# A change to a kernel

A Trainium2 kernel in raw Bass. Each change is traced through the code before it is run; then its result is given, and at the end why.

## The inputs

From the reference program:

~~~python
D_MODEL = 1024
BATCH = 1
SEQ = 512
DEPTH = 1
MLA_HEADS = 4
QK_NOPE_DIM = 64
QK_ROPE_DIM = 32
V_HEAD_DIM = 64
Q_RANK = D_MODEL // 4
KV_RANK = D_MODEL // 8
ROPE_BASE = 10000.0
Q_BLOCK = 128
SG_GROUPS = 4
SG_WIDTH = D_MODEL // 4
SG_CHUNK = 128
CONV_WIDTH = D_MODEL // 4
CONV_K = 3
POOL_WINDOWS = (2, 4, 8, 16)
POOL_WIDTH = D_MODEL // 4
POOL_GROUP = POOL_WIDTH // 4
N_BRANCH = 4
D_FF = 4 * D_MODEL
EPS = 1e-6
N_IN = Q_RANK + KV_RANK + QK_ROPE_DIM + 2 * SG_WIDTH + 3 * CONV_WIDTH + POOL_WIDTH + N_BRANCH * D_MODEL
_first_inputs = first_inputs
_narrow_inputs = first_inputs
N_HEADS_ATTN = 8
HEAD_DIM_ATTN = 64
V_DIM_ATTN = 2 * HEAD_DIM_ATTN
ATTN_WIDTH = N_HEADS_ATTN * V_DIM_ATTN
SSM_WIDTH = D_MODEL
SSM_HEADDIM = 64
N_HEADS_SSM = SSM_WIDTH // SSM_HEADDIM
SSM_GROUPS = 4
SSM_HEADS_PER_GROUP = N_HEADS_SSM // SSM_GROUPS
SSM_STATE = 128
CONV_WIDTH_2 = 5
CONV_CH = SSM_WIDTH + 2 * SSM_GROUPS * SSM_STATE
CHUNK = 128
D_MIX = ATTN_WIDTH + SSM_WIDTH
def setup_inputs(seed=0):
    out = dict(first_inputs(seed))
    for name, value in second_inputs(seed + 1).items():
        if name != "x":
            out[name + "_2"] = value
    for name, value in third_inputs(seed + 2).items():
        if name != "x":
            out[name + "_3"] = value
    return out
def setup_inputs(seed=0):
    import zlib
    import numpy as np
    out = dict(_drawn_inputs(seed))
    spreads = {}
    factors = {'cmp_pe_v_3': 4.774, 'ln1_g_3': 2.701, 'moe_b_group_3': 7.665}
    for name, (base, spread) in spreads.items():
        noise = np.random.default_rng([zlib.crc32(name.encode()), seed]).standard_normal(out[name].shape)
        drawn = base * np.exp(spread * noise) if base else spread * noise
        out[name] = __import__('jax').numpy.asarray(drawn.astype(out[name].dtype))
    for name, factor in factors.items():
        out[name] = (out[name] * factor).astype(out[name].dtype)
    return out
~~~

## The kernel

This version passes the check below. Parts that the changes do not touch are left out, as marked.

~~~python
import math
from contextlib import ExitStack
import numpy as np
import concourse.bass as bass
from concourse import mybir
F32 = mybir.dt.float32
I32 = mybir.dt.int32
U32 = mybir.dt.uint32
ALU = mybir.AluOpType
ACT = mybir.ActivationFunctionType
AX = mybir.AxisListType
P = 128
S = 512
D = 1024
NT = S // P
KD = D // P
# ... lines 17 to 21 left out
        self.sem, self.base, self.sent = sem, 0, 0
    def up(self, by=1):
        self.sent += by
        return by
    def at(self, n):
        return self.base + n
# ... lines 28 to 32 left out
        self.banks = [ctx.enter_context(nc.psum_tensor(f"bank{i}", [P, 512], F32)) for i in range(8)]
        self.chunks = []
        self.at = {}
# ... lines 36 to 41 left out
    def sig(self, name):
        if name not in self.signals:
            self.signals[name] = Signal(self.ctx.enter_context(self.nc.semaphore(name)))
        s = self.signals[name]
        s.base = s.sent
        return s
# ... lines 48 to 56 left out
        self.at[key] = len(self.chunks)
# ... lines 58 to 61 left out
        for part in self.chunks[n][1]:
# ... lines 63 to 90 left out
    own = {"v": c.sig("vector_order"), "a": c.sig("scalar_order")}
# ... lines 92 to 142 left out
        at = 0
# ... lines 144 to 166 left out
    squared, mean, root, done = (c.sig(x) for x in ("squares_summed", "mean_ready", "root_ready", "inverse_ready"))
# ... lines 168 to 189 left out
def to_features(c, source, dst, gain=None, width=D):
# ... lines 191 to 208 left out
    scores, peak, exps, flipped, copied, mixed, finished = (c.sig(n) for n in (
        "scores_ready", "peak_ready", "probs_ready", "probs_turned", "turned_copied", "mixed_ready", "output_written"))
# ... lines 211 to 253 left out
                    dve.tensor_scalar(high_of(u - 1), high_of(u - 1), -units[u - 1]["scale"], None,
                                      ALU.mult).then_inc(peak.sem, peak.up())
# ... lines 256 to 303 left out
        for half in range(2):
# ... lines 305 to 311 left out
        for half in range(2):
# ... lines 313 to 354 left out
    stats, mv, sd, shift = layer_norm_numbers(c)
    gain, bias = rows[:, 0, :], rows[:, 1, :]
    filled, got, var, root, scaled, centred, gained, normed, turned, emptied = (c.sig(n) for n in (
        "bank_filled", "rows_loaded_scalar", "variance_ready", "root_ready", "scale_ready", "rows_centred",
        "gain_applied", "normed", "rows_turned", "bank_emptied_by_scalar"))
    order, emptied_v, last_normed = c.sig("vector_order"), c.sig("bank_emptied_by_vector"), c.sig("last_tile_normed")
# ... lines 361 to 462 left out
    gain, work, junk = rows[:, 0, :], rows[:, 1, :], rows[:, 2, :]
    filled, got, squared, mean, root, added, squared2, scale, normed, turned, emptied = (c.sig(n) for n in (
        "bank_filled", "rows_loaded_scalar", "squares_summed", "mean_ready", "root_ready", "term_added",
        "new_squares_summed", "scale_ready", "normed", "rows_turned", "bank_emptied_by_scalar"))
    order, emptied_v = c.sig("vector_order"), c.sig("bank_emptied_by_vector")
# ... lines 468 to 565 left out
    for half in range(2):
# ... lines 567 to 570 left out
    for half in range(2):
# ... lines 572 to 585 left out
def tokens_from(c, key, xT, cols, dsts, empties=None, who=None, last=True):
# ... lines 587 to 623 left out
        self.order, self.opened, self.finished = (c.sig(tag + n) for n in ("vector_order", "gates_open",
                                                                           "scalar_order"))
# ... lines 626 to 631 left out
    def done(self, n, number):
        at = self.AHEAD.index((n, number)) if self.follows and n < 2 else 7 * n + self.ORDER.index(number)
        return self.product.at(at + 1)
# ... lines 635 to 729 left out
        first, (fifth, both, three) = self.first_of(n), self.parts[1:4]
        c12, c21, c22 = self.parts[4:7] if kind == "gated" else dsts[1:4]
        more = n + 1 < len(self.steps)
# ... lines 733 to 907 left out
        half, opening = n // self.per_half, n % self.per_half == 0
# ... lines 909 to 961 left out
        first, fifth, both, three = self.parts
        c11, c12, c21, c22 = token_quarters(self.rows[:, :, half * 512:half * 512 + 512])
        done = 7 * ((half + 1) * self.per_half - 1 - half)
# ... lines 965 to 998 left out
        done = 7 * ((half + 1) * self.per_half - 1 - half)
# ... lines 1000 to 1061 left out
    for half in range(2):
        for k in range(0, total, KD):
            c.plan((name, half, k), w[:, k:min(k + KD, total), half * 512:half * 512 + 512])
def sevens_and_layer_norm(c, name, hidden, gain_row, bias_row, rows, made, eps, follow, before=None,
                          sums=(5, 0), rest=((5, 3072), (5, 3584), (9, 2048), (9, 2560)), route=None,
                          closing=None):
    x, xT = c.x, c.xT
    stats, mv, sd, shift = layer_norm_numbers(c)
    gain, bias = rows[:, 0, :], rows[:, 1, :]
    filled, got, var, root, scaled, centred, gained, normed, turned, emptied = (c.sig(n) for n in (
        "bank_filled", "rows_loaded_scalar", "variance_ready", "root_ready", "scale_ready", "rows_centred",
        "gain_applied", "normed", "rows_turned", "bank_emptied_by_scalar"))
    order, emptied_v, last_normed, used = (c.sig(n) for n in ("vector_order", "bank_emptied_by_vector",
                                                              "last_tile_normed", "tile_added"))
# ... lines 1076 to 1209 left out
    gain, work, junk = rows[:, 0, :], rows[:, 1, :], rows[:, 2, :]
    filled, got, squared, mean, root, added, turned, emptied = (c.sig(n) for n in (
        "bank_filled", "rows_loaded_scalar", "squares_summed", "mean_ready", "root_ready", "term_added", "rows_turned",
        "bank_emptied_by_scalar"))
    order, emptied_v, used = c.sig("vector_order"), c.sig("bank_emptied_by_vector"), c.sig("tile_added")
# ... lines 1215 to 1322 left out
        at = 0
# ... lines 1324 to 1331 left out
    normed, gain = c.region(6, 0, NT, D), c.col["norm_mix_pre"]
    inv, junk = c.small[:, 100:104], c.region(8, 0, D)
    x_loaded = [c.sig(f"x_loaded{i}") for i in range(NT)]
    squared, mean, root, order, scaled, turned, columns_turned, columns_ready, emptied = (c.sig(n) for n in (
        "squares_summed", "mean_ready", "root_ready", "vector_order", "rows_scaled", "rows_turned", "columns_turned",
        "columns_ready", "bank_emptied_by_vector"))
    emptied_a = c.sig("bank_emptied_by_scalar")
    BY_SCALAR = (1, 3, 5)
    banks = [c.banks[n] for n in (0, 1, 2, 3, 4, 5, 7, 6)]
# ... lines 1341 to 1466 left out
    squared, mean, root, angles, sines, scaled, inverted = (c.sig(n) for n in (
        "squares_summed", "mean_ready", "root_ready", "angles_ready", "sines_ready", "rows_scaled", "inverse_ready"))
# ... lines 1469 to 1477 left out
    made_latents, order = c.sig("latents_made"), c.sig("vector_order")
# ... lines 1479 to 1495 left out
        for i, lo, hi, at in parts_of:
# ... lines 1497 to 1572 left out
    for half, b in pairs:
# ... lines 1574 to 1644 left out
    gain = staticmethod(lambda c: c.region(5, 0, 256))
    bias = staticmethod(lambda c: c.region(5, 256, 256))
# ... lines 1647 to 1650 left out
    half = ROPE // 2
# ... lines 1652 to 1685 left out
    half, at = ROPE // 2, QR + KVR
# ... lines 1687 to 1692 left out
    wuq, wukv, gain, bias = parts.wuq(c), parts.wukv(c), parts.gain(c), parts.bias(c)
    ws, bs, wp = parts.mix(c), parts.mix_bias(c), parts.pool_mix(c)
    half, E = ROPE // 2, NOPE + ROPE
# ... lines 1696 to 1700 left out
    stats = c.small[:, 0:24].rearrange("p (i b) -> p i b", i=NT)
    mv = c.small[:, 64:64 + 2 * NT].rearrange("p (i b) -> p i b", i=NT)
# ... lines 1703 to 1866 left out
AH, AHD, AVD = 8, 64, 128
# ... lines 1868 to 1870 left out
SH, SHD, SG, SN = 16, 64, 4, 128
# ... lines 1872 to 1970 left out
def paired_attention(c, qT, kT, v, dist, biased, slopes, negated, probs, mixed, turned, numbers, neg_lam, out):
    scale = AHD ** -0.5
# ... lines 1973 to 1979 left out
    with c.nc.Block() as block:
# ... lines 1981 to 2048 left out
        def _(act):
            for t in range(N + 4):
# ... lines 2051 to 2057 left out
                if u >= 0:
                    h, i = pairs[u]
                    act.wait_ge(added.sem, added.at(u + 1))
                    act.activation(out[:, i, h * AVD:(h + 1) * AVD], c.banks[6 + u % 2][:, 0:AVD], ACT.Copy,
                                   scale=of(inverse, u, 0)).then_inc(finished.sem, finished.up())
                if t < N:
                    for part in range(2):
# ... lines 2065 to 2067 left out
                        act.activation(probs[t % 2][part], negated[t % 2][part], ACT.Exp, bias=of(least, t, part),
                                       scale=-1.0, accum_out=of(total, t, part)).then_inc(exps.sem, exps.up())
# ... lines 2070 to 2073 left out
def group_rms_to_features(c, y, groups, eps, squares, dst, gain, before=None, after=None, aside=None, copies=None,
# ... lines 2075 to 2081 left out
    multiplied, squared, mean, root, normed, turned, order = (c.sig(x) for x in (
# ... lines 2083 to 2096 left out
    with c.nc.Block() as block:
# ... lines 2098 to 2117 left out
        def _(act):
# ... lines 2119 to 2121 left out
            if alone:
                for i in range(NT + 2):
                    if i < NT:
                        act.activation(squares[:, i, :], y[:, i, :], ACT.Square,
                                       accum_out=of(i)).then_inc(squared.sem, squared.up())
                    if i >= 2:
                        act.wait_ge(inverted.sem, inverted.at(i - 1))
                        act.activation(y[:, i - 2, :], y[:, i - 2, :], ACT.Copy,
                                       scale=of(i - 2)).then_inc(normed.sem, normed.up())
# ... lines 2131 to 2192 left out
class HeadNorm:
# ... lines 2194 to 2200 left out
    def squares(self, act):
        for i in range(NT):
            for h in range(self.heads):
                y, inv = self.head(i, h)
                act.activation(self.junk[:, (h % 4) * P:(h % 4 + 1) * P], y, ACT.Square,
                               accum_out=inv).then_inc(self.squared.sem, self.squared.up())
# ... lines 2207 to 2217 left out
    def scale(self, act, i):
# ... lines 2219 to 2236 left out
class GatedNorm:
# ... lines 2238 to 2304 left out
    def act(self, act):
        def copy(i):
            act.wait_ge(self.turned.sem, self.turned.at(2 * i + 2))
            for j in range(4):
                act.activation(self.dst[:, 4 + j, i * P:(i + 1) * P], self.bank[:, j * P:(j + 1) * P], ACT.Copy,
                               scale=self.gain[:, 4 + j:5 + j]).then_inc(self.copied_a.sem, self.copied_a.up())
        width = D // self.groups
        for i in range(NT + 1):
            if i < NT:
                act.wait_ge(self.gated.sem, self.gated.at(i + 1))
                for g in range(self.groups):
                    at = i * self.groups + g
                    act.activation(self.z[:, i, g * width:(g + 1) * width], self.y[:, i, g * width:(g + 1) * width],
                                   ACT.Square, accum_out=self.inv[:, at:at + 1]).then_inc(self.squared.sem,
                                                                                          self.squared.up())
            if i:
                act.wait_ge(self.mean.sem, self.mean.at(i))
                act.activation(self.of(i - 1), self.of(i - 1), ACT.Sqrt).then_inc(self.root.sem, self.root.up())
# ... lines 2323 to 2326 left out
def state_space(c, a, mixT, heads):
# ... lines 2328 to 2341 left out
    def tables(pool):
        part = lambda q: c.ident[:, 32 * q + SH:32 * q + 2 * SH]
        pool.tensor_tensor(dt_rows, part(0), part(1), ALU.add).then_inc(made.sem, made.up())
        for q in (2, 3):
            pool.wait_ge(made.sem, made.sent)
            pool.tensor_tensor(dt_rows, dt_rows, part(q), ALU.add).then_inc(made.sem, made.up())
# ... lines 2348 to 2398 left out
    with nc.Block() as block:
# ... lines 2400 to 2427 left out
        def _(dve):
# ... lines 2429 to 2453 left out
            def sums():
# ... lines 2455 to 2458 left out
                dve.tensor_tensor(t0, tot, acs, ALU.subtract).then_inc(v1.sem, v1.up())
            def weights():
# ... lines 2461 to 2463 left out
                for d in range(2):
                    dve.tensor_tensor(first[:, d], logs[:, 2], logs[:, 1 - d], ALU.subtract).then_inc(order.sem,
# ... lines 2466 to 2469 left out
                dve.tensor_tensor(base, logs[:, 0], first[:, 0], ALU.subtract).then_inc(order.sem, order.up())
# ... lines 2471 to 2481 left out
        def _(act):
            def exponents():
# ... lines 2484 to 2487 left out
                act.activation(t0, t0, ACT.Ln, bias=1.0).then_inc(e2.sem, e2.up())
# ... lines 2489 to 2496 left out
            act.activation(dt_parts, c.banks[4][:, :], ACT.Copy).then_inc(dt_copied.sem, dt_copied.up())
            heads.squares(act)
            for n, aside in enumerate((exponents, None, None, growths, None, None)):
                if 1 <= n <= 4:
                    for j in range(4):
# ... lines 2502 to 2507 left out
                        act.activation(xbc[:, tile, :], raw[:, j, :], ACT.Copy,
                                       scale=c.col["conv_w_2"][:, 32 + tile:33 + tile]).then_inc(weighed_once.sem,
                                                                                                 weighed_once.up())
                sevens.act(act, n)
                if 1 <= n <= 4:
                    for tile in range(4 * n - 4, 4 * n):
                        act.wait_ge(tapped.sem, tapped.at(tile + 1))
                        act.activation(xbc[:, tile, :], xbc[:, tile, :], ACT.Silu,
                                       bias=c.col["conv_b_2"][:, tile:tile + 1]).then_inc(conv.sem, conv.up())
# ... lines 2517 to 2520 left out
                for i in {2: (0,), 3: (1,), 4: (2, 3)}.get(n, ()):
                    heads.scale(act, i)
# ... lines 2523 to 2592 left out
    def decay_group(n, i, g):
# ... lines 2594 to 2603 left out
        def empty(act, bank, order):
            for r in range(4):
                last = act.activation(e[:, r * P:(r + 1) * P], bank[:, r * P:(r + 1) * P], ACT.Exp,
                                      bias=base[:, i, 4 * g + r:4 * g + r + 1])
            if i < NT - 1:
                for d, tile in ((0, i), (1, NT - 1 - i)):
                    for r in range(4):
                        h = 4 * g + r
                        last = act.activation(xdec[d][:, g, r * SHD:(r + 1) * SHD], xs[:, tile, h * SHD:(h + 1) * SHD],
                                              ACT.Copy, scale=wdec[:, d, tile, h:h + 1])
# ... lines 2614 to 2653 left out
    def carried_group(n, i, g):
# ... lines 2655 to 2660 left out
        def empty(act, bank, order):
# ... lines 2662 to 2664 left out
            for k, (d, tile) in enumerate(tiles):
                for r in range(4):
                    h, lo = 4 * g + r, k * 256 + r * SHD
                    last = act.activation(tmp[:, n % 2, lo:lo + SHD], bank[:, lo:lo + SHD], ACT.Copy,
                                          scale=grow[:, d, tile, h:h + 1])
# ... lines 2670 to 2687 left out
    return GatedNorm(c, y, z, SG, EPS2, mixT[:, 8:16, :], c.col["ssm_norm_w_2"])
NH, NHD, NG = 8, 64, 2
# ... lines 2690 to 2694 left out
def plan_third(c, a):
# ... lines 2696 to 2701 left out
    for k in ("xa_wk_3", "w_out_3", "xa_wq_3", "xa_wv_3"):
        if k == "w_out_3":
            plan_rows(c, k, a[k][0], KD)
            continue
# ... lines 2706 to 2713 left out
class Memory:
# ... lines 2715 to 2748 left out
    def copy_first_keys(self, act):
        for made, at, n, bank in ((2, 0, 2, 6), (3, 2, 1, 7)):
            act.wait_ge(self.made.sem, self.made.at(made))
            act.activation(self.kT[:, at:at + n, :],
                           self.c.banks[bank][:, 0:n * MEM].rearrange("p (k t) -> p k t", k=n),
                           ACT.Copy).then_inc(self.copied.sem, self.copied.up())
# ... lines 2755 to 2757 left out
    def copy_last_keys(self, act, banks):
        for n in range(2):
            act.wait_ge(self.made.sem, self.made.at(2 * n + 6))
            at = 4 + 2 * n
            act.activation(self.kT[:, at:at + 2, :], self.c.banks[banks[n]][:, :].rearrange("p (k t) -> p k t", k=2),
                           ACT.Copy).then_inc(self.copied.sem, self.copied.up())
        act.wait_ge(self.copied.sem, self.copied.at(5))
def third_mixers(c, a, down2_hidden, down2_left):
# ... lines 2766 to 2779 left out
    sevens_and_layer_norm(c, "down2", down2_hidden, a["ln2_g_2"][0], a["ln2_b_2"][0], c.region(9, 0, 2, D),
                          c.region(11, 0, NT, D), EPS2, Follower(c, steps, xT, (11, 0), (10, 0), (9, 2048)),
# ... lines 2782 to 2802 left out
    def values_and_gates(i):
        def run(act, bank, order):
            act.activation(vW[:, i, :], bank[:, 0:P], ACT.Copy).then_inc(order.sem, order.up())
# ... lines 2806 to 2839 left out
    sevens_and_layer_norm(c, "w_out_3", mixT, a["ln1_g_3"][0], a["ln1_b_3"][0], c.region(9, 0, 2, D),
                          c.region(7, 0, NT, D), EPS2, Follower(c, steps, xT, (10, 0), (8, 0), (11, 0)),
                          rest=((5, 3072), (5, 3584), (8, 3072), (8, 3584)))
    return cross_attention(c, memory, qT)
def branch_attention(c, qT, keys, values, masks, gates, out):
    scale = NHD ** -0.5
# ... lines 2846 to 2868 left out
    with c.nc.Block() as block:
        @block.tensor
        def _(pe):
            for t in range(N + 3):
# ... lines 2873 to 2893 left out
                if u >= 0:
# ... lines 2895 to 2901 left out
                    for a in range(2):
                        at = (3 * a + b) * NHD
                        cols = slice((j // 2) * NHD, (j // 2 + 1) * NHD)
                        for n, (k, m) in enumerate(tiles(i, b)):
                            value = values[b][:, k // P, cols] if b else values[0][0:m, j // 2, :]
# ... lines 2907 to 2911 left out
        def _(dve):
            for t in range(N + 4):
                if t < N:
# ... lines 2915 to 2917 left out
                    for a in range(2):
# ... lines 2919 to 2921 left out
                        dve.tensor_tensor_reduce(
                            out=negated[t % 2][a][:, 0:n], in0=c.banks[2 * (t % 2) + a][:, 0:n], in1=hidden, scale=-scale,
                            scalar=3e38, op0=ALU.add, op1=ALU.min,
                            accum_out=least_of(t, a)).then_inc(lowest.sem, lowest.up())
# ... lines 2926 to 2949 left out
        def _(act):
            for t in range(N + 2):
# ... lines 2952 to 2954 left out
                if t < N:
                    j, i, b = units[t]
                    n = width(i, b)
                    for a in range(2):
# ... lines 2959 to 2963 left out
                        act.activation(probs[t % 2][a][:, 0:n], negated[t % 2][a][:, 0:n], ACT.Exp, bias=least_of(t, a),
                                       scale=-1.0, accum_out=total_of(t, a)).then_inc(exps.sem, exps.up())
            act.activation(c.small[:, 96:97], c.ones[:, 0:1], ACT.Sqrt).then_inc(rooted.sem, rooted.up())
# ... lines 2967 to 2972 left out
def sparse_attention(c, a, w2, blocks, qT, kS, kW, vS, vW, gates, mixT, memory, gated):
# ... lines 2974 to 3030 left out
    group_rms_to_features(c, out, 1, EPS3, c.region(11, 2048, NT, 512), mixT[:, 0:4, :], c.col["nsa_norm_g_3"],
                          aside=memory.turns, copies=memory.copy_turns, meanwhile=gated.clear_blocks)
class GatedStart:
# ... lines 3034 to 3063 left out
    def keys(self, act, order):
        act.activation(self.c.small[:, 97:98], self.c.ones[:, 0:1], ACT.Gelu_apprx_tanh).then_inc(order.sem, order.up())
        for h in range(HH):
            act.activation(self.hk[:, h, :], self.hk[:, h, :], ACT.Copy,
                           scale=self.one_less[:, h:h + 1]).then_inc(order.sem, order.up())
# ... lines 3069 to 3083 left out
def gated_recurrence(c, hq, hk, hf, hv, hgate, mixT, memory, gated):
# ... lines 3085 to 3103 left out
    gained, state_ready, order, filled, emptied = (c.sig(n) for n in (
# ... lines 3105 to 3107 left out
    with nc.Block() as block:
        @block.tensor
        def _(pe):
            def near_products(bank, k, q):
                for i in range(NT):
                    for h in range(HH):
                        for m in range(4):
                            cols = slice(i * P + 32 * m, i * P + 32 * m + 32)
                            at = (i * HH + h) * 32
                            last = pe.matmul(bank[32 * m:32 * m + 32, at:at + 32], k[:, h, cols], q[:, h, cols],
# ... lines 3118 to 3120 left out
            for v, span in enumerate(spans):
# ... lines 3122 to 3130 left out
                if v < len(small):
                    near_products(near[v + 1], k_of[v], q_of[v])
                    continue
# ... lines 3134 to 3153 left out
            for i in range(NT - 1):
# ... lines 3155 to 3159 left out
                last.then_inc(gained.sem, gained.up())
            pe.wait_ge(spread.sem, spread.at(4 + 3 * NT))
            for i in range(NT):
                if i:
                    pe.wait_ge(state_ready.sem, state_ready.at(i))
                for h in range(HH):
                    cols = slice(h * P, (h + 1) * P)
                    last = pe.matmul(far[i][:, cols], blocks[:, i * HH + h, :], hv[:, i, cols], start=h == 0, stop=i == 0,
                                     skip_group_check=True)
                    if i:
                        last = pe.matmul(far[i][:, cols], q_of[7][:, h, tile(i)], states[:, i - 1, cols], start=False,
# ... lines 3171 to 3173 left out
        def _(dve):
# ... lines 3175 to 3206 left out
            for i in range(NT - 1):
                dve.wait_ge(gained.sem, gained.at(i + 1))
                bank = (near[5], near[2], near[3])[i]
                if i == 0:
                    dve.tensor_copy(states[:, 0, :], bank[:, :]).then_inc(state_ready.sem, state_ready.up())
                    continue
# ... lines 3213 to 3220 left out
        def _(act):
            for v, span in enumerate(spans):
# ... lines 3223 to 3226 left out
                act.activation(halves(q_of[v + 1], span)[:, :, 0, :], halves(q_of[v], span)[:, :, 0, :],
                               ACT.Copy).then_inc(copied.sem, copied.up())
                act.activation(halves(k_of[v + 1], span)[:, :, 1, :], halves(k_of[v], span)[:, :, 1, :],
                               ACT.Copy).then_inc(copied.sem, copied.up())
# ... lines 3231 to 3233 left out
            for m in range(4):
                r = slice(32 * m, 32 * m + 32)
                act.activation(blocks[r, :, r], att[r, :, :], ACT.Copy).then_inc(spread.sem, spread.up())
            act.wait_ge(spanned.sem, spanned.at(LAST))
            for i in range(NT):
                src = far[i][:, :].rearrange("p (h t) -> p h t", h=HH)
                dst = blocks[:, i * HH:(i + 1) * HH, :]
                for r, cols in ((slice(0, 32), slice(32, 64)), (slice(64, 96), slice(96, 128)),
                                (slice(0, 64), slice(64, 128))):
                    act.activation(dst[r, :, cols], src[r, :, cols], ACT.Copy).then_inc(spread.sem, spread.up())
            for i in range(NT):
                act.wait_ge(filled.sem, filled.at(i + 1))
                act.activation(out[:, i, :], far[i][:, :], ACT.Copy).then_inc(emptied.sem, emptied.up())
# ... lines 3247 to 3250 left out
    group_rms_to_features(c, out, HH, EPS3, c.region(11, 0, NT, 512), mixT[:, 4:8, :], c.col["hg_norm_g_3"],
                          after=hgate, aside=lambda pe, i: memory.keys(pe, 4 + i, (4, 5)),
                          copies=lambda act: memory.copy_last_keys(act, (4, 5)))
def cross_attention(c, memory, qT):
# ... lines 3255 to 3266 left out
    for h in range(XH):
        for i in range(NT):
# ... lines 3269 to 3275 left out
            units.append({"keys": MEM, "scale": XD ** -0.5, "score": score, "masks": [],
# ... lines 3277 to 3284 left out
MAX_PAIRS = 32
class Router:
    def __init__(self, c, a, take):
        self.c, self.a = c, a
        self.bias, self.logits, self.scratch = take(40), take(NT, 40), take(NT, NGR)
# ... lines 3290 to 3317 left out
    def prepare(self, pool):
        c, a = self.c, self.a
        made, got = self.made, self.got
        pool.dma_start(self.bias[:, 0:NGR], a["moe_b_group_3"][0].partition_broadcast(P)).then_inc(got.sem, got.up(16))
        pool.dma_start(self.bias[:, 8:40], a["moe_b_expert_3"][0].partition_broadcast(P)).then_inc(got.sem, got.up(16))
# ... lines 3323 to 3325 left out
        pool.memset(self.bias[:, NGR:8], NEG).then_inc(made.sem, made.up())
# ... lines 3327 to 3356 left out
    def reorder(self, act, i, ready):
        signal, count = ready
        act.wait_ge(signal.sem, count)
        act.activation(self.rows[i].rearrange("p (k f) -> p k f", k=KD),
                       self.c.x[:, i, :].rearrange("p (f k) -> p k f", k=KD),
                       ACT.Copy).then_inc(self.reordered.sem, self.reordered.up())
# ... lines 3363 to 3391 left out
    def act(self, act):
        act.wait_ge(self.ready.sem, self.ready.at(2))
        for i in range(NT):
            act.activation(self.scratch[:, i, :], self.logits[:, i, 0:NGR], ACT.Exp, bias=self.neg_top[:, i:i + 1],
                           accum_out=self.total[:, i:i + 1]).then_inc(self.powers.sem, self.powers.up())
            act.wait_ge(self.powers.sem, self.powers.sent)
        act.activation(self.weight[:, 1, :], self.weight[:, 1, :], ACT.Exp).then_inc(self.powers.sem, self.powers.up())
    def dve(self, dve):
        order, logits = self.order, self.logits
        dve.wait_ge(self.routed.sem, self.routed.at(NT - 1))
        dve.tensor_tensor(logits[:, 0:NT - 1, :],
                          self.c.banks[0][:, 0:40 * (NT - 1)].rearrange("p (i n) -> p i n", i=NT - 1),
                          self.bias.unsqueeze(1).to_broadcast([P, NT - 1, 40]), ALU.add).then_inc(order.sem, order.up())
# ... lines 3405 to 3407 left out
        dve.tensor_tensor(logits[:, NT - 1, :], self.logits_bank(NT - 1), self.bias, ALU.add).then_inc(order.sem,
# ... lines 3409 to 3422 left out
        dve.tensor_tensor(self.weight[:, 1, :], self.etop[:, :, 1], self.etop[:, :, 0],
                          ALU.subtract).then_inc(self.ready.sem, self.ready.up())
# ... lines 3425 to 3448 left out
    def list_experts(self, dve):
# ... lines 3450 to 3482 left out
        dve.tensor_tensor(self.shift_over, all_large, n_pairs, ALU.subtract).then_inc(order.sem, order.up())
# ... lines 3484 to 3486 left out
        dve.tensor_tensor(last_of, row, self.shift_over, ALU.subtract).then_inc(order.sem, order.up())
# ... lines 3488 to 3513 left out
def mixture_of_experts(c, a, mixed, out):
# ... lines 3515 to 3530 left out
    def first_numbers(dve, order):
        dve.tensor_tensor(order_of, last_small, any_rest, ALU.subtract).then_inc(order.sem, order.up())
        dve.tensor_tensor(first, last_large, larges, ALU.subtract).then_inc(order.sem, order.up())
# ... lines 3534 to 3544 left out
    sevens_and_layer_norm(c, "xa_wo_3", mixed, a["ln2_g_3"][0], a["ln2_b_3"][0], c.region(10, 0, 2, D),
                          c.region(11, 0, NT, 512), EPS2, None, sums=(8, 0),
                          rest=((8, 3072), (8, 3584), (11, 2048), (0, 0)), route=route)
    def number_slots(dve, numbered):
# ... lines 3549 to 3552 left out
        dve.tensor_tensor(small_base, small_base, large_end, ALU.subtract).then_inc(order.sem, order.up())
# ... lines 3554 to 3558 left out
        dve.scalar_tensor_tensor(out=large_step, in0=first, scalar=float(PAIR), in1=small_base, op0=ALU.mult,
                                 op1=ALU.subtract).then_inc(order.sem, order.up())
# ... lines 3561 to 3600 left out
def expert_pairs(c, a, route, slots, number_slots, pair_tokens, by_slot, by_pair, result):
# ... lines 3602 to 3605 left out
    tokens, tokensT = c.region(8, 0, D), c.region(8, 1024, KD, P)
# ... lines 3607 to 3614 left out
    gain, bias = c.region(10, 0, 2, D)[:, 0, :], c.region(10, 0, 2, D)[:, 1, :]
# ... lines 3616 to 3632 left out
    y_copied_v, y_copied_a, woven, mixed, added = (c.sig(n) for n in (
        "outputs_copied_vector", "outputs_copied_scalar", "weights_placed", "outputs_mixed", "outputs_added"))
    numbers_stored, rows_copied, raised, got = (c.sig(n) for n in (
        "numbers_spread", "number_rows_copied", "rows_scaled", "rows_loaded_scalar"))
    stats, mv, sd, _ = layer_norm_numbers(c)
    weighed, spread_out = c.sig("branch_weighed"), c.sig("attention_spread")
    cleared = c.sig("skip_ready")
    regular = lambda count: [(landed[0][n].sem, count) for n in (0, 1, 3, 4)]
    ahead = [c.sig(n) for n in ("first_tap_done", "tap_added", "taps_done", "decays_summed")]
    found, stepped, asked = c.sig("next_tokens_found"), c.sig("pair_stepped"), c.sig("tokens_asked")
# ... lines 3643 to 3648 stand in the diff
            more = sync.value_load(trips_i[0:1, 0:1], min_val=1, max_val=MAX_PAIRS - 1)
            def expert(at):
                return sync.value_load(expert_i[0:1, at], min_val=0, max_val=NE - 1)
            def load(n, s, e):
                name, dst = (("moe_w_gate_3", gate_w), ("moe_w_up_3", up_w), ("moe_w_down_3", down_w))[n]
                src = a[name][0][bass.ds(e, 1), :, :].rearrange("o (p k) n -> p (o k) n", p=P)
                sync.dma_start(dst[s], src).then_inc(landed[s][n].sem, 16)
            def load_half(n, s, e, half):
                name, dst = (("moe_w_gate_3", gate_w), ("moe_w_up_3", up_w))[n]
                src = a[name][0][bass.ds(e, 1), :, :].rearrange("o (p k) n -> p (o k) n", p=P)
# ... lines 3659 to 3695 left out
            with sync.Fori(2, more) as it:
# ... lines 3697 to 3706 left out
            sync.dma_start(bias, a["ln3_b_3"][0].partition_broadcast(P)).then_inc(got.sem, got.up(16))
            for i in range(NT + 1):
                sync.wait_ge(normed.sem, normed.at(i + 1))
                tile, cols = min(i, NT - 1), (slice(0, D) if i < NT - 1 else slice((i - NT + 1) * 512, (i - NT + 2) * 512))
                sync.dma_start(result[0, tile * P:(tile + 1) * P, cols], x[:, tile, cols]).then_inc(written.sem, 16)
            sync.wait_ge(written.sem, written.at(16 * (NT + 1)))
        @block.gpsimd
        def _(pool):
            more = pool.value_load(trips_i[0:1, 0:1], min_val=1, max_val=MAX_PAIRS - 1)
# ... lines 3716 to 3726 left out
            with pool.Fori(0, more) as it:
                pool.wait_ge(turns_done.sem, it * 2 + 4)
                gather(it + 2, it + asked.at(1))
            pool.wait_ge(tokens_landed.sem, more * 16 + 16)
        @block.tensor
        def _(pe):
            more = pe.value_load(trips_i[0:1, 0:1], min_val=1, max_val=MAX_PAIRS - 1)
# ... lines 3734 to 3749 left out
            def up_products(count, gate, up, ready):
                for k in range(KD):
# ... lines 3752 to 3754 left out
                    pe.matmul(gate_bank[low, :], tokensT[:, k, 0:WIDE], gate(k), start=k == 0, stop=k == KD - 1)
                    last = pe.matmul(up_bank[high, :], tokensT[:, k, 0:WIDE], up(k), start=k == 0, stop=k == KD - 1)
                last.then_inc(wide_done.sem, 1)
                for k in range(KD):
# ... lines 3759 to 3761 left out
                    for n, (w, s) in enumerate(((gate(k), 0), (gate_w[1][:, k, :], 1), (up(k), 0), (up_w[1][:, k, :], 1))):
                        last = pe.matmul(quad_bank[quarter[n], :], tokensT[:, k, WIDE + 32 * s:WIDE + 32 * s + 32],
# ... lines 3764 to 3786 left out
            def mix(j, bank, alone=True):
                pe.matmul(bank[:, :], chosen[:, (j // 2) * P:(j // 2 + 1) * P], y[:, (j % 2) * 512:(j % 2 + 1) * 512],
                          start=alone, stop=True).then_inc(mixed.sem, 1)
# ... lines 3790 to 3835 left out
            with pe.Fori(1, more) as it:
# ... lines 3837 to 3840 left out
            pe.wait_ge(added.sem, more * 8 + START)
            for j in range(5):
                rows_to_bank(j)
            pe.wait_ge(y_copied_v.sem, more * 2 + 2)
            pe.wait_ge(y_copied_a.sem, more * 2 + 2)
            pe.wait_ge(woven.sem, more * 4 + 3)
# ... lines 3847 to 3855 left out
        def _(dve):
            number_slots(dve, numbered)
            def copy_tokens(count):
                dve.wait_ge(turns_done.sem, count)
                dve.tensor_copy(tokensT[:, 0:4, :].rearrange("p k t -> p (k t)"), turned[0][:, :]).then_inc(copied_v.sem, 1)
# ... lines 3861 to 3889 left out
            def add(j, bank, sem, count):
                dve.wait_ge(mixed.sem, count)
# ... lines 3892 to 3907 left out
            more = dve.value_load(trips_i[0:1, 0:1], min_val=1, max_val=MAX_PAIRS - 1)
# ... lines 3909 to 3923 left out
            with dve.Fori(0, more) as it:
# ... lines 3925 to 3927 left out
                    dve.wait_ge(added.sem, it * 8 + (j + START))
                    add(j, mixing[j], added.sem, it * 8 + (j + 1))
                copy_tokens(it * 2 + 5)
                find_tokens(it + 1)
                for j in range(2, 8):
                    dve.wait_ge(added.sem, it * 8 + (j + START))
                    add(j, mixing[j], added.sem, it * 8 + (j + 1))
                dve.wait_ge(woven.sem, it * 4 + 4)
                place_weights(it * 4 + 4)
                copy_outputs(it + 2)
            def normalize(i):
# ... lines 3939 to 3947 stand in the diff
                dve.wait_ge(gained.sem, gained.at(2 * i + 2))
                for cols in (slice(0, D),) if i < NT - 1 else (slice(0, 512), slice(512, D)):
# ... lines 3950 to 3956 stand in the diff
                dve.wait_ge(order.sem, order.sent)
                dve.bn_aggr(mv[:, i, :], stats[:, i, :, :]).then_inc(order.sem, order.up())
                dve.wait_ge(order.sem, order.sent)
                dve.tensor_scalar(sd[:, i:i + 1], mv[:, i, 1:2], 1.0, EPS2, ALU.mult, ALU.add).then_inc(var.sem, var.up())
                normalize(i)
        @block.scalar
        def _(act):
            more = act.value_load(trips_i[0:1, 0:1], min_val=1, max_val=MAX_PAIRS - 1)
            def copy_tokens(count):
                act.wait_ge(turns_done.sem, count)
                act.activation(tokensT[:, 4:8, :].rearrange("p k t -> p (k t)"), turned[1][:, :],
                               ACT.Copy).then_inc(copied_a.sem, 1)
# ... lines 3969 to 3974 left out
            def copy_hidden(count):
                act.wait_ge(flat_done.sem, count)
                act.activation(hT, gate_bank[:, :].rearrange("p (k t) -> p k t", k=FFE // P),
                               ACT.Copy).then_inc(hidden_copied.sem, 1)
            def copy_outputs(count):
                act.wait_ge(down_done.sem, count)
                act.activation(y[low, 512:1024], down_bank[1][high, :], ACT.Copy).then_inc(y_copied_a.sem, 1)
                act.wait_ge(down_quad_done.sem, count)
                act.activation(y[high, 512:1024], down_quad_bank[high, :], ACT.Copy).then_inc(y_copied_a.sem, 1)
# ... lines 3984 to 3996 left out
            copy_tokens(4)
            for i in range(NT):
                act.activation(x[:, i, :], x[:, i, :], ACT.Copy, scale=ALPHA).then_inc(raised.sem, raised.up())
            with act.Fori(0, more) as it:
                act.wait_ge(hidden_done.sem, it + 1)
                gate(it + 2)
                act.wait_ge(quad_hidden_done.sem, it + 1)
                gate_quad(it + 2)
                copy_tokens(it * 2 + 6)
                act.wait_ge(down_quad_done.sem, it + 1)
# ... lines 4007 to 4015 stand in the diff
        c.x = c.region(0, 0, NT, D)
        c.xT = c.region(1, 0, KD, S)
        plan_first(c, a)
        plan_second(c, a)
        plan_third(c, a)
        setup_constants(c, a)
        ff2_hidden, ff2_left = first_block(c, a)
        down2_hidden, down2_left = second_block(c, a, ff2_hidden, ff2_left)
        mixed = third_mixers(c, a, down2_hidden, down2_left)
        mixture_of_experts(c, a, mixed, out)
# ... lines 4026 to 4040 left out
~~~

## The check

Each version is built for the chip and then run in the instruction-level simulator with its race detector on. The run must end, and the outputs must be finite and agree with the reference within bounds. A version can fail by a data race, a semaphore race, a deadlock, NaN or inf, wrong values, a read of memory that it has not written, or a refusal by the build. The simulator fills memory that was never written with NaN and refuses most reads of bytes that still belong to an earlier tile. The race detector takes semaphore waits and drains, with what follows from them, as order. Queue order serves between TensorE's matmuls and transposes, except in the row-tile case below; on another engine it does not order a compute instruction's write after an earlier compute instruction's read, whatever the distance. It also counts as data races, when nothing orders them, two engines on one PSUM bank and 32-partition quadrant, reads included; two matmuls from different row tiles of one tiling mode into one bank and quadrant; and two Pool instructions in which different Q7 cores both read or both write the same 16 partitions, the cores being counted from each operand's start partition. A wait on an engine's compute instruction covers its earlier compute instructions. Most reads of SBUF or PSUM bytes last written under another tensor's name are refused, padding included.

## Change 1, to the kernel above

~~~diff
--- before.py
+++ after.py
@@ -3643,6 +3643,7 @@
     var, root, gained, normed, order, written = (c.sig(n) for n in (
         "variance_ready", "root_ready", "gain_applied", "normed", "vector_order", "result_written"))
     START = 8
+    own, averaged = c.sig("scalar_order"), c.sig("rows_centred")
     with nc.Block() as block:
         @block.sync
         def _(sync):
@@ -3939,9 +3940,11 @@
                 dve.wait_ge(order.sem, order.sent)
                 for half in range(2):
                     cols = slice(half * 512, (half + 1) * 512)
+                    if i >= 2:
+                        dve.wait_ge(averaged.sem, averaged.at(2 * (i - 2) + half + 1))
                     dve.scalar_tensor_tensor(out=x[:, i, cols], in0=c.banks[2 * i + half][:, :], scalar=mv[:, i, 0:1],
-                                             in1=gain[:, cols], op0=ALU.subtract, op1=ALU.mult).then_inc(gained.sem,
-                                                                                                        gained.up())
+                                             in1=gain[:, cols], op0=ALU.add if i >= 2 else ALU.subtract,
+                                             op1=ALU.mult).then_inc(gained.sem, gained.up())
                 dve.wait_ge(root.sem, root.at(i + 1))
                 dve.reciprocal(sd[:, i:i + 1], sd[:, i:i + 1]).then_inc(order.sem, order.up())
                 dve.wait_ge(order.sem, order.sent)
@@ -3950,7 +3953,11 @@
                     dve.scalar_tensor_tensor(out=x[:, i, cols], in0=x[:, i, cols], scalar=sd[:, i:i + 1],
                                              in1=bias[:, cols], op0=ALU.mult, op1=ALU.add).then_inc(normed.sem, normed.up())
             dve.wait_ge(got.sem, got.at(32))
+            dve.memset(mv[:, 2, 1:2], EPS2).then_inc(order.sem, order.up())
             for i in range(NT):
+                if i >= 2:
+                    normalize(i)
+                    continue
                 for half in range(2):
                     dve.wait_ge(mixed.sem, more * 8 + (2 * i + half + 1))
                     dve.bn_stats(stats[:, i, half, :], c.banks[2 * i + half][:, :]).then_inc(order.sem, order.up())
@@ -4007,9 +4014,27 @@
                 copy_hidden(it + 2)
                 act.wait_ge(mixed.sem, it * 8 + 8)
                 copy_outputs(it + 2)
-            for i in range(NT):
+            for i in range(2):
                 act.wait_ge(var.sem, var.at(i + 1))
                 act.activation(sd[:, i:i + 1], sd[:, i:i + 1], ACT.Sqrt).then_inc(root.sem, root.up())
+            def done(instruction):
+                instruction.then_inc(own.sem, own.up())
+                act.wait_ge(own.sem, own.sent)
+            aside = tokensT[:, 4:8, :].rearrange("p k t -> p (k t)")
+            for i in range(2, NT):
+                part = lambda n: stats[:, i, n // 2, n % 2:n % 2 + 1]
+                for half in range(2):
+                    act.wait_ge(mixed.sem, more * 8 + (2 * i + half + 1))
+                    done(act.activation(aside, c.banks[2 * i + half][:, :], ACT.Copy, accum_out=part(half)))
+                done(act.activation(part(0), part(0), ACT.Identity, bias=part(1)))
+                done(act.activation(mv[:, i, 0:1], part(0), ACT.Copy, scale=-1.0 / D))
+                for half in range(2):
+                    act.activation(aside, c.banks[2 * i + half][:, :], ACT.Square, bias=mv[:, i, 0:1],
+                                   accum_out=part(2 + half)).then_inc(averaged.sem, averaged.up())
+                    act.wait_ge(averaged.sem, averaged.sent)
+                done(act.activation(part(2), part(2), ACT.Identity, bias=part(3)))
+                act.activation(sd[:, i:i + 1], part(2), ACT.Sqrt, bias=mv[:, 2, 1:2],
+                               scale=1.0 / D).then_inc(root.sem, root.up())
 def block_stack(nc, a, out):
     with ExitStack() as ctx:
         c = Core(nc, ctx)
~~~

### Trace

1. The hunks in order.
   - Setup: takes two signals, `own` ("scalar_order") and `averaged` ("rows_centred").
   - `normalize`, for tiles 2 and 3: adds DVE waits on `averaged`, and the first op becomes ADD of `mv[:, i, 0:1]`.
   - DVE tail: a memset of `mv[:, 2, 1:2]` to EPS2. Tiles 2 and 3 skip bn_stats, bn_aggr and the `var` op.
   - Scalar tail: the old sqrt runs for tiles 0 and 1. Tiles 2 and 3 get sums on ScalarE from banks 4 to 7, with scratch in `tokensT[:, 4:8, :]`, partials in `stats[:, i]`, the mean in `mv[:, i, 0:1]` and the root in `sd`.

2. Signals. `sig` sets `s.base = s.sent`, so reused names start from their present count. Act increments `own` through `own.up()` and waits on `own.sent`: one more than before each time, met only by the instruction just issued. `averaged` rises four times: i=2 gives 1 and 2, i=3 gives 3 and 4. DVE waits for `2 * (i - 2) + half + 1`, which is 1, 2, 3, 4. One engine alone increments each. The unseen lines of this function do not show another holder of either name; the printed signal lists have none.

3. Counts of `var` and `root`. DVE raises `var` for i=0 and 1 only, and act waits `var.at(1)` and `var.at(2)`. `root` rises twice in the old loop and once per new tile, total 4; DVE waits `root.at(i + 1)`, up to 4. These agree.

4. Does the cycle close on itself? DVE tile 0: mixed +1, +2, `var` 1, then root 1 from act. Tile 1 likewise. Act then needs only `mixed` at more*8+5 and up, from PE. DVE tile 2 waits for averaged 1, then root 3; neither asks anything of DVE beyond `var` 2. PE's last mixes go to separate banks 0 to 7, and the printed part holds no PE wait on the tail. No cycle is visible.

5. Who writes the EPS bytes before act's Sqrt reads them? The memset precedes both `var` increments on DVE. Act waits `var.at(2)` before the tile loop, and a wait on an engine's compute instruction covers its earlier compute instructions. bn_aggr now writes `mv[:, 0, :]` and `mv[:, 1, :]` only. Act writes `mv[:, 2, 0:1]`, the neighbouring column, so EPS2 stays for i=3 too.

6. Is the scratch free? `tokensT[:, 4:8, :]` was last written by act's `copy_tokens(it * 2 + 6)` and is read by PE products. Its size is 4*128 = 512 columns, the width of a bank, and the same rearranged view is already written by `copy_tokens`. PE reads come before the final mixes in PE issue order, and act waits `mixed` at more*8+5, which covers them.
   The last copy_tokens may fetch a pair that PE never multiplies. Could that write be unordered with the scratch write? Act's subsequent `copy_outputs(it + 2)` raises `y_copied_a`, PE waits `y_copied_a.sem, more * 2 + 2` before the final mixes, and act waits for those mixes. The chain covers the earlier copy as well. DVE writes only `tokensT[:, 0:4, :]`.

7. Scratch rewrites inside the tail, i=2. Copy of bank 4 writes `aside`, own wait; Copy of bank 5, own wait; Identity, own wait; Copy to mv, own wait; Square of bank 4, averaged 1 awaited; Square of bank 5, averaged 2 awaited; Identity, own wait; Sqrt. Every dependent read, `part(1)`, `part(0)`, `mv[:, i, 0:1]` as bias, `part(3)`, follows a wait on its writer. This matters because on ScalarE an accumulator result used by the next op unwaited is read stale, as the Trainium skill's VectorE page says. Sqrt at i=2 is not awaited, but i=3 writes stats[3], mv[3], sd[3] and `aside`, none of which Sqrt writes or reads, and it reads nothing that Sqrt writes.

8. PSUM banks. Act reads bank 4 after mixed +5, when PE may write 5: another bank. DVE at that time reads at most banks 2 and 3. For tile 2, half 0, DVE reads bank 4 after averaged 1, while act squares bank 5. DVE reads bank 5 after averaged 2. Act's next banks are 6 and 7. At tile 3 the same holds with 6 after averaged 3 and 7 after averaged 4. No bank and quadrant is shared in time, so the PSUM collision rule is kept.
   Did DVE lose its `mixed` waits for tiles 2 and 3? Averaged 1 lies behind act's waits at more*8+5 and +6, so PE's writes of both banks, and its earlier reads of the x rows, are ordered before DVE writes `x[:, 2, cols]`. Tile 3 follows from +7 and +8.

9. Does act's writing of `stats[:, 2..3]` and `mv[:, 2..3, 0:1]` meet earlier DVE use? DVE's loop work ends with copies PE awaits through `y_copied_v` at more*2+2, before the mixes. The DVE tail writes stats[0] and stats[1] only. The last dimension of `stats` must hold two entries; bn_stats writes it at `stats[:, i, half, :]`, and the six-wide `small[:, 0:24]` view elsewhere with NT=4 is of a similar kind. The definition in `layer_norm_numbers` is left out, but two halves and at least two entries per half are certain for bn_stats.

10. Arithmetic. part(0)+part(1) is the sum over 1024; times -1/D gives minus the mean. Square with this bias gives (x-mean)^2 per half. The sum times 1/D plus EPS2 under Sqrt equals the old sqrt(var*1.0 + EPS2). DVE computes (x + (-mean))*gain, then times 1/sd plus bias. Tiles 0 and 1 keep subtraction with the positive mean from bn_aggr. The signs match, and ordinary F32 sums of 512 terms are accurate enough.

11. Legality. ScalarE may read PSUM; outputs go to SBUF. Bias operands are [P, 1]. Square with accum_out and Copy from PSUM both exist in the kernel; Copy with accum_out is new, and the skill says ACTIVATE can give an accumulator output without excluding a function. Identity with a pointer bias fits `func(scale * in + bias)`. The Python names `done`, `aside` and `part` become local to act's function; the printed lines before them use none of these, while lines 3969–3974 and 3984–3996 are left out.

12. Neighbours in `normalize`: tile 2 opens with a wait on `order.sent`, already satisfied by tile 1's reciprocal, harmless. `gained.at(2 * i + 2)` still counts two per tile, and `normed` still five in all for the sync stores.

13. Weighing. No certain fault appears. The riskiest new access is the scratch write over `tokensT[:, 4:8, :]`, closed by act's wait on `mixed` at more*8+5 together with PE's wait on `y_copied_a`. Residual doubt lies in Copy with an accumulator output and in omitted names. The forecast is a pass.

Verdict before the run: it passes the check (chance of passing: 85 in 100).

### Result

The version passed the check.

## Why change 1 passed

A near version failed with a data race:

~~~text
PsumBankConflict: PSUM bank conflict (core 0): Activation READ(bank4) and the earlier DVE READ(bank4) both use PSUM bank 4, partitions 0-31, and nothing orders them: the earlier instruction is DVE instruction #2613 and engine Activation is only synchronized with DVE instructions through #2608.
[cut]
~~~

From that version to this one:

~~~diff
--- before.py
+++ after.py
@@ -3939,8 +3939,8 @@
             def normalize(i):
                 dve.wait_ge(order.sem, order.sent)
-                if i >= 2:
-                    dve.wait_ge(averaged.sem, averaged.at(i - 1))
                 for half in range(2):
                     cols = slice(half * 512, (half + 1) * 512)
+                    if i >= 2:
+                        dve.wait_ge(averaged.sem, averaged.at(2 * (i - 2) + half + 1))
                     dve.scalar_tensor_tensor(out=x[:, i, cols], in0=c.banks[2 * i + half][:, :], scalar=mv[:, i, 0:1],
                                              in1=gain[:, cols], op0=ALU.add if i >= 2 else ALU.subtract,
@@ -4028,9 +4028,9 @@
                     done(act.activation(aside, c.banks[2 * i + half][:, :], ACT.Copy, accum_out=part(half)))
                 done(act.activation(part(0), part(0), ACT.Identity, bias=part(1)))
-                act.activation(mv[:, i, 0:1], part(0), ACT.Copy, scale=-1.0 / D).then_inc(averaged.sem, averaged.up())
-                act.wait_ge(averaged.sem, averaged.at(i - 1))
+                done(act.activation(mv[:, i, 0:1], part(0), ACT.Copy, scale=-1.0 / D))
                 for half in range(2):
-                    done(act.activation(aside, c.banks[2 * i + half][:, :], ACT.Square, bias=mv[:, i, 0:1],
-                                        accum_out=part(2 + half)))
+                    act.activation(aside, c.banks[2 * i + half][:, :], ACT.Square, bias=mv[:, i, 0:1],
+                                   accum_out=part(2 + half)).then_inc(averaged.sem, averaged.up())
+                    act.wait_ge(averaged.sem, averaged.sent)
                 done(act.activation(part(2), part(2), ACT.Identity, bias=part(3)))
                 act.activation(sd[:, i:i + 1], part(2), ACT.Sqrt, bias=mv[:, 2, 1:2],
~~~

On banks 4 to 7 the easiest thing to break is two engines reading one bank. ScalarE squares `c.banks[2 * i + half]` with `bias=mv[:, i, 0:1]`, and VectorE reads that bank in the first `scalar_tensor_tensor` of `normalize`. Both need only the negated mean, so that value alone does not keep them apart.

Here the `Square` of each half raises `averaged`, and VectorE waits `averaged.at(2 * (i - 2) + half + 1)` before that same half: 1 and 2 for banks 4 and 5, then 3 and 4 for banks 6 and 7. VectorE may read bank 4 while ScalarE squares bank 5, which is another bank.

The near version raised `averaged` on the mean's `Copy` and let VectorE wait `averaged.at(i - 1)`. VectorE's read of bank 4 then had nothing between it and ScalarE's `Square` of bank 4. The message names those two reads, Activation against DVE instruction #2613; that the Activation read is the `Square` is likely, since the message gives no opcode.

The deciding rule is in the message and in the Trainium skill's PSUM page: two engines on one bank and 32-partition quadrant collide, read against read included. The chip raises `PSUM_COLLISION` and mostly gives the readers wrong data. Neither version's chip run is shown: not run.

The trace in hindsight. The forecast was right. Step 8 decided it: bank 4 goes to VectorE after `averaged` 1 while ScalarE squares bank 5, and step 2's counts 1, 2, 3, 4 match both loops. Step 6 rested partly on left-out lines, since the final mixes after the `y_copied_a.sem, more * 2 + 2` wait are not printed. Step 9 inferred the shape of `stats`, whose definition is left out. The pass settles for the check the doubts over `Copy` with `accum_out`, the omitted names and that shape; a chip was not run.

To carry over. When a change lets a second engine read a PSUM bank for statistics, raise the releasing semaphore on that engine's last read of the bank or on a later compute instruction of that engine, not on a value computed before that read, and match the count per bank; two reads alone collide when nothing orders them.
